# A change to a kernel

A Trainium2 kernel in raw Bass. Each change is traced through the code before it is run; then its result is given, and at the end why.

## The inputs

From the reference program:

~~~python
D_MODEL = 1024
BATCH = 1
SEQ = 1024
DEPTH = 1
N_MEM = 256
EPS = 1e-6
NEG_INF = -1e30
Q_BLOCK = 128
MLA_HEADS = 8
MLA_NOPE = 64
MLA_ROPE = 32
MLA_V = 64
MLA_Q_RANK = 256
MLA_KV_RANK = 128
ROPE_THETA = 10000.0
NSA_HEADS = 8
NSA_KV_GROUPS = 2
NSA_HD = 64
CMP_LEN = 32
CMP_STRIDE = 16
CMP_HIDDEN = 128
SLC_LEN = 64
SLC_TOPK = 16
WIN = 512
FORCE_SCORE = 1e9
REL_BUCKETS = 32
REL_MAX_EXACT = 16
REL_MAX_DIST = 512
MEM_HEADS = 4
MEM_HD = 64
N_EXPERTS = 32
TOP_K = 4
D_FF = 1024
SWIGLU_LIMIT = 7.0
SWIGLU_ALPHA = 1.702
MOE_BLOCK = 128
D_MIX = MLA_HEADS * MLA_V + NSA_HEADS * NSA_HD
IN_SPLIT_SIZES = (MLA_Q_RANK, MLA_KV_RANK, MLA_ROPE, NSA_HEADS * NSA_HD) + (NSA_KV_GROUPS * NSA_HD,) * 6 + (3 * NSA_HEADS,)
IN_COLS = sum(IN_SPLIT_SIZES)
kernel_name = "hymba_mla_nsa_t5bias_memxattn_gptoss_moe"
~~~

The reference program's inputs, by name, type and shape:

~~~text
x: float32 [1, 1024, 1024]
mem: float32 [1, 256, 1024]
g_attn_norm: float32 [1, 1024]
w_in: float32 [1, 1024, 1720]
g_cq: float32 [1, 256]
w_uq: float32 [1, 256, 768]
g_ckv: float32 [1, 128]
w_ukv: float32 [1, 128, 1024]
g_q_mla: float32 [1, 96]
g_k_mla: float32 [1, 96]
cmp_k_pos: float32 [1, 32, 64]
cmp_k_w1: float32 [1, 32, 64, 128]
cmp_k_w2: float32 [1, 128, 64]
cmp_v_pos: float32 [1, 32, 64]
cmp_v_w1: float32 [1, 32, 64, 128]
cmp_v_w2: float32 [1, 128, 64]
g_q_nsa: float32 [1, 64]
g_k_nsa: float32 [1, 64]
rel_table: float32 [32, 8]
g_out_mla: float32 [1, 512]
g_out_nsa: float32 [1, 512]
w_out: float32 [1, 1024, 1024]
g_mem_norm: float32 [1, 1024]
g_mem_src: float32 [1, 1024]
w_mq: float32 [1, 1024, 256]
w_mkv: float32 [1, 1024, 512]
g_mq: float32 [1, 64]
g_mk: float32 [1, 64]
w_mo: float32 [1, 256, 1024]
g_moe_norm: float32 [1, 1024]
router_w: float32 [1, 1024, 32]
router_b: float32 [1, 32]
w_gate_up: float32 [1, 32, 1024, 2048]
b_gate_up: float32 [1, 32, 2048]
w_down: float32 [1, 32, 1024, 1024]
b_down: float32 [1, 32, 1024]
~~~

## The kernel

This version passes the check below. Parts that the changes do not touch are left out, as marked.

~~~python
from contextlib import ExitStack
import numpy as np
import concourse.bass as bass
from concourse import mybir
F32 = mybir.dt.float32
U32 = mybir.dt.uint32
I32 = mybir.dt.int32
ALU = mybir.AluOpType
ACT = mybir.ActivationFunctionType
AX = mybir.AxisListType
P = 128
D = 1024
# ... lines 13 to 27 left out
NE, TOPK, FF = 32, 4, 1024
LIMIT, ALPHA = 7.0, 1.702
# ... lines 30 to 37 left out
CAP = S
CREDIT = 16
def give_credit(eng, sems):
    for s in sems:
        eng.sem_inc(s, CREDIT)
class Chain:
    def __init__(self, eng, sem, turn=0, per=0):
        self.eng, self.sem, self.base, self.per, self.n = eng, sem, turn * per, per, 0
    def __call__(self, ins):
        ins.then_inc(self.sem, 1)
        self.n += 1
        self.eng.wait_ge(self.sem, CREDIT + self.base + self.n)
# ... lines 50 to 53 left out
def hold(eng, sem):
    eng.sem_inc(sem)
class Env:
    pass
def add_tools(nc, e, ctx):
    e.sb = lambda n, s, d=F32: ctx.enter_context(nc.sbuf_tensor(n, s, d))
    e.sems, e.plain_sems = [], []
    def sem(name):
        e.sems.append(nc.alloc_semaphore(name=name))
        return e.sems[-1]
# ... lines 64 to 71 left out
    e.sem = sem
    e.ps = ctx.enter_context(nc.psum_tensor("ps" + str(nc.next_id()), [P, 8, 512], F32))
    return e.sb, e.sem, e.ps
def stage_setup(nc, e):
    with ExitStack() as ctx:
        sb, sem, ps = add_tools(nc, e, ctx)
# ... lines 78 to 82 left out
        s_in, s_tab, s_rows, s_rowsum = sem("u_in"), sem("u_table"), sem("u_rows"), sem("u_row_done")
        s_out = sem("u_rev_stored")
        with nc.Block() as block:
            @block.gpsimd
            def _(pool):
                give_credit(pool, e.sems)
            @block.sync
            def _(sp):
# ... lines 91 to 99 left out
            def _(dve):
                dve.memset(table[:, :], 0.0).then_inc(s_tab, 1)
                dve.wait_ge(s_in, CREDIT + 16 * 4)
                for k, neg in enumerate((negrow, negwin)):
                    dve.wait_ge(s_rows, CREDIT + k + 1)
                    dve.tensor_tensor(rev[:, k, :].rearrange("h (c n) -> h c n", c=3), ps[0:HN + 1, 0:3, 0:REV // 3],
                                      neg[:, :].rearrange("h (c n) -> h c n", c=3), ALU.add).then_inc(s_rowsum, 1)
            @block.tensor
            def _(pe):
# ... lines 109 to 116 left out
def stage_project(nc, e):
    with ExitStack() as ctx:
        sb, sem, ps = add_tools(nc, e, ctx)
# ... lines 120 to 153 left out
        s_w, s_ssq, s_std, s_xn, s_xT, s_hT = (sem("a_" + n) for n in ("weights", "ssq", "std", "xn", "xT", "hT"))
        s_pr, s_prA, s_prD, s_st1, s_std1, s_cn, s_cT, s_cTd = (sem("a_" + n) for n in ("proj", "projA", "projD", "st1", "std1", "cn", "cT", "cTd"))
        s_up, s_upA, s_upD, s_st2, s_std2, s_nq, s_qk, s_gt = (sem("a_" + n) for n in ("up", "upA", "upD", "st2", "std2", "nq", "qk", "gates"))
        s_oT, s_oTA, s_oTD, s_st, s_dch, s_ach = (sem("a_" + n) for n in ("outT", "outTA", "outTD", "stored", "dve_chain", "act_chain"))
        s_qkg, s_ra, s_ro, s_eps = sem("a_qkg"), sem("a_ra"), sem("a_ro"), sem("a_eps")
        s_x, s_trig = e.dma_sem("a_x"), e.dma_sem("a_trig")
        DVE_A = 17
        with nc.Block() as block:
            @block.gpsimd
            def _(pool):
# ... lines 164 to 174 left out
            def _(sp):
# ... lines 176 to 219 left out
            def _(act):
                act.wait_ge(s_w, CREDIT + 16 * 28)
                act.wait_ge(s_eps, CREDIT + 1)
                with act.Fori(0, NT // 2) as u:
# ... lines 224 to 226 left out
                    for b in range(2):
# ... lines 228 to 231 left out
                        act.activation(st[b][:, 1:2], st[b][:, 0:1], ACT.Sqrt, bias=eps[:, 0:1], scale=1.0 / D).then_inc(s_std, 1)
# ... lines 233 to 237 left out
                    for b in range(2):
                        t = 2 * u + b
                        act.wait_ge(s_st1, CREDIT + t + 1)
                        act.activation(st1[b][:, :], st1[b][:, :], ACT.Sqrt, bias=eps[:, 0:1]).then_inc(s_std1, 1)
# ... lines 242 to 247 left out
                    for b in range(2):
                        t = 2 * u + b
                        act.wait_ge(s_st2, CREDIT + t + 1)
                        act.activation(st2[b][:, :], st2[b][:, :], ACT.Sqrt, bias=eps[:, 0:1], scale=1.0 / QK).then_inc(s_std2, 1)
# ... lines 252 to 261 left out
            def _(dve):
                dve.memset(eps[:, :], EPS).then_inc(s_eps, 1)
                dve.wait_ge(s_w, CREDIT + 16 * 28)
                with dve.Fori(0, NT // 2) as u:
# ... lines 266 to 312 left out
                    for b in range(2):
# ... lines 314 to 321 left out
                        dve.tensor_reduce(st2[b][:, :], sqk, AX.X, ALU.add).then_inc(s_st2, 1)
                    for b in range(2):
# ... lines 324 to 338 left out
                        dve.tensor_tensor(x2, ra[b][:, 2, :, :], ra[b][:, 3, :, :], ALU.add).then_inc(s_qk, 1)
# ... lines 340 to 346 left out
            def _(pe):
# ... lines 348 to 396 left out
def stage_compress(nc, e):
    with ExitStack() as ctx:
        sb, sem, ps = add_tools(nc, e, ctx)
# ... lines 400 to 414 left out
        s_in, s_ps, s_dv, s_act, s_out = (sem("c_" + n) for n in ("in", "pe", "dve", "act", "stored"))
        with nc.Block() as block:
            @block.gpsimd
            def _(pool):
                give_credit(pool, e.sems)
            @block.sync
            def _(sp):
# ... lines 422 to 435 left out
            def _(pe):
# ... lines 437 to 458 left out
            def _(act):
# ... lines 460 to 463 left out
                act.activation(st[:, :], st[:, :], ACT.Sqrt, bias=eps[0:NCMP, 0:1], scale=1.0 / HD).then_inc(s_act, 1)
            @block.vector
            def _(dve):
# ... lines 467 to 491 left out
def stage_attend(nc, e):
# ... lines 493 to 507 left out
    with ExitStack() as ctx:
        sb, sem, ps = add_tools(nc, e, ctx)
# ... lines 510 to 549 left out
        with nc.Block() as block:
            @block.gpsimd
            def _(pool):
                pool.memset(sc[:, :, :, :], 0.0).then_inc(s_set, 1)
            @block.sync
            def _(sp):
# ... lines 556 to 600 left out
            def _(pe):
                def scores(u):
# ... lines 603 to 609 left out
                    for piece, c0, w in pieces(u):
                        if piece >= 2:
                            pe.wait_ge(s_m, 2 * (piece - 1))
                        for h in range(2):
                            half = slice(h * HD, (h + 1) * HD)
                            out = ps[:, 2 * (piece % 2) + h, 0:w]
                            cols = slice(lo + c0, lo + c0 + w)
# ... lines 617 to 633 left out
                def values(u):
# ... lines 635 to 641 left out
                    for n, t in enumerate(ts):
                        for h in range(2):
                            out = ps[h * VD:(h + 1) * VD, 6 + u % 2, 0:P]
                            cols = slice(n * P, (n + 1) * P)
# ... lines 646 to 672 left out
            def copy_probs(eng, u, h, g):
                n = len(tiles(*UNITS[u][1:]))
                w = P * (min(n, 4 * g + 4) - 4 * g)
                eng.wait_ge(s_t[h], TURNS[u] + g + 1)
                if u >= 2:
                    eng.wait_ge(s_o, u - 1)
                return pT[:, u % 2, h, 512 * g:512 * g + w], ps[:, 4 + h, 0:w]
            @block.scalar
            def _(act):
# ... lines 682 to 708 left out
            def _(dve):
# ... lines 710 to 714 left out
                def peak(u, c):
# ... lines 716 to 721 left out
                    piece, c0, w = pieces(u)[c]
                    for h in range(2):
                        dve.wait_ge(s_s, 2 * piece + h + 1)
                        if c:
                            dve.wait_ge(s_m, 2 * (piece - 1) + h + 1)
                        elif u >= DEPTH:
                            dve.wait_ge(s_t[h], TURNS[u - DEPTH + 1])
                        dve.tensor_tensor_reduce(sc[:, k, h, c0:c0 + w], ps[:, 2 * (piece % 2) + h, 0:w], bias_of(u, h, c0, w), -1.0,
                                                 nm[:, k, h, c - 1:c] if c else 3.0e38, ALU.add, ALU.min, nm[:, k, h, c:c + 1]).then_inc(s_m, 1)
# ... lines 731 to 738 left out
                def finish(u):
# ... lines 740 to 752 left out
                    else:
                        dve.scalar_tensor_tensor(y[:, hp % 2, q, 0, :], O[:, 0, :], co[:, k, 0:1], y[:, hp % 2, q, 0, :], ALU.mult, ALU.add)
                        dve.scalar_tensor_tensor(y[:, hp % 2, q, 1, :], O[:, 1, :], co[:, k, 1:2], y[:, hp % 2, q, 1, :], ALU.mult, ALU.add).then_inc(s_y, 1)
# ... lines 756 to 773 left out
def stage_memory(nc, e):
    with ExitStack() as ctx:
        sb, sem, ps = add_tools(nc, e, ctx)
# ... lines 777 to 785 left out
        none = sb("none", [P, 2 * NE * CAP // P], U32)
        s_in, s_pe, s_act, s_dv, s_z, s_k = (sem("m_" + n) for n in ("in", "pe", "act", "dve", "rows_unused", "key"))
        with nc.Block() as block:
            @block.sync
            def _(sp):
# ... lines 791 to 796 left out
                sp.dma_start(e.d_tok.rearrange("(p n) o -> p (n o)", p=P), none[:, :]).then_inc(s_z, 16)
                sp.wait_ge(s_z, CREDIT + 17)
            @block.gpsimd
            def _(pool):
                give_credit(pool, e.sems)
                pool.memset(none[:, :], NOBODY).then_inc(s_z, 1)
            @block.scalar
            def _(act):
                act.wait_ge(s_in, CREDIT + 80)
                for i in range(MT):
# ... lines 807 to 809 left out
                    act.activation(st[:, 1:2], st[:, 0:1], ACT.Sqrt, bias=eps[:, 0:1], scale=1.0 / D).then_inc(s_act, 1)
                    act.wait_ge(s_dv, CREDIT + 7 * i + 5)
                    act.activation(sk[:, :], sk[:, :], ACT.Sqrt, bias=eps[:, 0:1], scale=1.0 / MHD).then_inc(s_act, 1)
            @block.vector
            def _(dve):
# ... lines 815 to 844 left out
            def _(pe):
# ... lines 846 to 859 left out
def stage_mix(nc, e):
    with ExitStack() as ctx:
        sb, sem, ps = add_tools(nc, e, ctx)
        NX = NT
        ident, before, ones = sb("ident_x", [P, P]), sb("before", [P, P]), sb("ones", [P, P])
# ... lines 865 to 884 left out
        s_first, s_wout, s_rest, s_set = sem("x_first"), sem("x_wout"), sem("x_rest"), sem("x_set")
        s_y, s_x = [sem(f"x_y{i}") for i in range(2)], [sem(f"x_x{i}") for i in range(NX)]
        s_h3st = [sem(f"x_h3_stored{i}") for i in range(2)]
        s_sc, s_dv, s_ak = e.dma_sem("x_scattered"), sem("x_dve"), sem("x_act")
        m = {n: sem("x_m_" + n) for n in ("yn yT yTd o1 x1 h2 h2T h2Td q qsum qd qT qTd s mx p pT pTc O on oT oTd mo x2 h3 h3T h3Td lg gx g4 "
# ... lines 890 to 895 left out
        with nc.Block() as block:
            @block.sync
            def _(sp):
# ... lines 899 to 931 left out
            def _(pool):
# ... lines 933 to 943 left out
            def _(act):
# ... lines 945 to 949 left out
                def ssy(k):
# ... lines 951 to 953 left out
                    act.activation(sy[:, k, :], sy[:, k, :], ACT.Sqrt, bias=eps[:, 0:1], scale=1.0 / 512).then_inc(m["ssy"], 1)
                act.wait_ge(s_set, C + 2)
                ssy(0)
                for t in range(NT + DEEP - 1):
                    a, b, c, d = tiles_of(t)
                    if b is not None:
                        act.wait_ge(m["qsum"], C + b + 1)
                        act.activation(sq4[:, b, :], sq4[:, b, :], ACT.Sqrt, bias=eps[:, 0:1], scale=1.0 / MHD).then_inc(m["qn"], 1)
                    if t + 1 < NT:
                        ssy(t + 1)
                    if d is not None:
                        act.wait_ge(m["gx"], C + d + 1)
                        act.activation(g4[:, d, :], m8[:, d, 0:TOPK], ACT.Exp, bias=gs[:, d, 0:1], accum_out=gs[:, d, 1:2]).then_inc(m["g4"], 1)
                    if a is not None:
                        act.wait_ge(m["x1"], C + a + 1)
                        step(act.activation(junk[:, :], x[:, a % NX, :], ACT.Square, accum_out=s1[:, a:a + 1]))
                        act.activation(s1[:, a:a + 1], s1[:, a:a + 1], ACT.Sqrt, bias=eps[:, 0:1], scale=1.0 / D).then_inc(m["ss1"], 1)
# ... lines 971 to 975 left out
                    if c is not None:
                        act.wait_ge(m["x2"], C + c + 1)
                        step(act.activation(junk[:, :], x[:, c % NX, :], ACT.Square, accum_out=s2[:, c:c + 1]))
                        act.activation(s2[:, c:c + 1], s2[:, c:c + 1], ACT.Sqrt, bias=eps[:, 0:1], scale=1.0 / D).then_inc(m["ss2"], 1)
            @block.vector
            def _(dve):
# ... lines 982 to 986 left out
                def wait(name, k, per=1):
                    dve.wait_ge(m[name], C + per * (k + 1))
# ... lines 989 to 1005 left out
                for t in range(NT + DEEP - 1):
# ... lines 1007 to 1010 left out
                    if b is not None:
# ... lines 1012 to 1014 left out
                        dve.tensor_reduce(sq4[:, b, :], qsq[:, :, :], AX.X, ALU.add).then_inc(m["qsum"], 1)
# ... lines 1016 to 1040 left out
                    if d is not None:
# ... lines 1042 to 1045 left out
                        dve.tensor_reduce(gm[:, :], tmp[:, :, :].rearrange("p k e -> p e k"), AX.X, ALU.add).then_inc(m["msk"], 1)
                    if t + 1 < NT:
                        normed_y(t + 1)
                    if a is not None:
                        wait("o1", a)
                        dve.wait_ge(s_x[a % NX], C + 16 * (a // NX + 1))
                        dve.tensor_tensor(halves(x[:, a % NX, :]), ps[:, 2:4, :], halves(x[:, a % NX, :]), ALU.add).then_inc(m["x1"], 1)
# ... lines 1053 to 1076 left out
                    if d is not None:
                        wait("bd", d)
                        dve.tensor_tensor(halves(x[:, d % NX, :]), ps[:, 2:4, :], halves(x[:, d % NX, :]), ALU.add).then_inc(m["x3"], 1)
                    if c is not None:
                        wait("mo", c)
                        dve.tensor_tensor(halves(x[:, c % NX, :]), ps[:, 0:2, :], halves(x[:, c % NX, :]), ALU.add).then_inc(m["x2"], 1)
# ... lines 1083 to 1093 left out
            def _(pe):
                def wait(name, k, per=1):
                    if k is not None and k >= 0:
                        pe.wait_ge(m[name], C + per * (min(k, NT - 1) + 1))
# ... lines 1098 to 1101 left out
                def project(src, w, cols, bank, n=KD):
                    for k in range(n):
                        mm = pe.matmul(ps[:, bank, 0:cols.stop - cols.start], src[:, k, :], w[:, k, cols], start=(k == 0), stop=(k == n - 1))
                    return mm
                pe.wait_ge(s_first, C + 16 * N_FIRST)
                for t in range(NT + DEEP - 1):
# ... lines 1108 to 1112 left out
                    if b is not None:
# ... lines 1114 to 1117 left out
                        project(h2T, w_mq, slice(0, MH * MHD), 6).then_inc(m["q"], 1)
# ... lines 1119 to 1122 left out
                    if a is not None:
# ... lines 1124 to 1128 left out
                        project(yT, w_out, slice(0, 512), 2)
                    if d is not None:
                        wait("h3Td", d)
                        wait("gmT", d - 1)
                        project(h3T, rw, slice(0, NE), 7).then_inc(m["lg"], 1)
# ... lines 1134 to 1145 left out
                    if a is not None:
                        project(yT, w_out, slice(512, 1024), 3).then_inc(m["o1"], 1)
# ... lines 1148 to 1159 left out
                    if b is not None:
# ... lines 1161 to 1163 left out
                        for j in range(MH):
                            r = slice(MHD * (j % 2), MHD * (j % 2 + 1))
# ... lines 1166 to 1179 left out
                    if c is not None:
                        wait("oTd", c)
                        wait("pTc", c)
                        project(oT, w_mo, slice(0, 512), 0, n=2)
                        project(oT, w_mo, slice(512, 1024), 1, n=2).then_inc(m["mo"], 1)
# ... lines 1185 to 1188 left out
def stage_plan(nc, e):
    with ExitStack() as ctx:
        sb, sem, ps = add_tools(nc, e, ctx)
# ... lines 1192 to 1196 left out
        s_in, s_dv, s_out = sem("p_in"), sem("p_dve"), sem("p_out")
        with nc.Block() as block:
            @block.gpsimd
            def _(pool):
                give_credit(pool, e.sems)
            @block.sync
            def _(sp):
# ... lines 1204 to 1212 left out
            def _(dve):
# ... lines 1214 to 1223 left out
                for k in range(1, CAP // PASS):
                    step(dve.tensor_scalar(a[:, :], cnt[:, :], float(k * PASS), None, ALU.is_gt))
                    step(dve.tensor_tensor(npas[:, :], npas[:, :], a[:, :], ALU.add))
                step(dve.tensor_tensor_scan(ends[:, :], ones[:, :], npas[:, :], 0.0, ALU.mult, ALU.add))
                step(dve.tensor_scalar(done[:, :], ends[:, :], pidx[:, 0:1], None, ALU.is_le))
                step(dve.tensor_reduce(r[:, 0:1], done[:, :], AX.X, ALU.add))
                step(dve.tensor_tensor(a[:, :], done[:, :], npas[:, :], ALU.mult))
                step(dve.tensor_reduce(r[:, 1:2], a[:, :], AX.X, ALU.add))
# ... lines 1232 to 1235 left out
                step(dve.tensor_reduce(r[:, 3:4], a[:, :], AX.X, ALU.add))
# ... lines 1237 to 1239 left out
                step(dve.scalar_tensor_tensor(r[:, 5:6], r[:, 4:5], float(CAP), r[:, 2:3], ALU.mult, ALU.add))
# ... lines 1241 to 1243 left out
                step(dve.tensor_reduce(r[:, 7:10], steps[:, 1:4, :], AX.X, ALU.add))
                step(dve.tensor_copy(plan[:, :], r[:, 4:12]))
def stage_experts(nc, e):
    with ExitStack() as ctx:
        sb, sem, ps = add_tools(nc, e, ctx)
        NCH = 4
        JD = FF // P
        CF = FF // NCH
        FULL, HALF, QUARTER = P, P // 2, P // 4
        ident = sb("ident_e", [P, P])
        wg = sb("wg", [P, NCH, KD, 512])
        wd = sb("wd", [P, NCH, 2, D])
        src, dst = sb("src", [P, 2, 2], U32), sb("dst", [P, 2, 2], U32)
        xg, xT = sb("xg", [P, 2, D]), sb("xT_e", [P, KD, PASS])
        bias = sb("bias", [P, 2 * FF])
        gu, gg, ss, uu, vv = sb("gu", [P, 2 * CF]), sb("gg", [P, CF]), sb("ss", [P, CF]), sb("uu", [P, CF]), sb("vv", [P, CF])
        aa = sb("aa", [P, 7, CF])
        aT = sb("aT", [P, JD, PASS])
        ys = sb("ys_e", [P, 2, D])
        s_id, s_src, s_dst, s_xT, s_xTc, s_xset = (sem("e_" + n) for n in
            ("ident", "source_rows", "target_rows", "rowsT", "rowsT_copied", "rows_set"))
# ... lines 1265 to 1277 stand in the diff
        ACT_BANK = {"q": (2,), "g": (2, 4), "h": (3, 7), "f": (6, 7, 6, 7)}
        ARMS = {64: "h", 96: "qh", 128: "f", 160: "qf", 192: "hf", 224: "qhf", 256: "ghf"}
        def rows_left(eng, i):
            return eng.value_load(e.plan[0:1, bass.ds(8 * i + 2, 1)], min_val=0, max_val=CAP)
        def expert(eng, i):
            return eng.value_load(e.plan[0:1, bass.ds(8 * i, 1)], min_val=0, max_val=NE - 1)
        def first_slot(eng, i):
            return eng.value_load(e.plan[0:1, bass.ds(8 * i + 1, 1)], min_val=0, max_val=NE * CAP - PASS)
        def flag(eng, i, n):
            return eng.value_load(e.plan[0:1, bass.ds(8 * i + 3 + n, 1)], min_val=0, max_val=1)
        def by_rows(eng, n, body, sizes=tuple(sorted(ARMS))):
            if len(sizes) == 1:
                body(sizes[0])
                return
            half = len(sizes) // 2
            with eng.If(n > sizes[half - 1]):
# ... lines 1294 to 1307 stand in the diff
                sp.dma_start(ident[:, :], e.c_ident).then_inc(s_id, 16)
                with sp.Fori(0, NPASS) as i:
                    n = rows_left(sp, i)
                    ex = expert(sp, i)
                    with sp.If(n > 0):
                        one = bass.ds(ex, 1)
                        for c in range(NCH):
                            sp.wait_ge(s_gu["h"], CREDIT + 2 * i + c // 2 + 1 - 2)
                            hold(sp, e.sp_passed)
                            sp.wait_ge(s_gu["f"], CREDIT + 4 * i + c + 1 - 4)
                            hold(sp, e.sp_passed)
                            sp.dma_start(wg[:, c, :, :], e.w_gate_up[0][one, :, c * 512:(c + 1) * 512].rearrange("o (k p) n -> p (o k) n", p=P)).then_inc(s_wg[c], 16)
                        for k in "qghf":
                            sp.wait_ge(s_rd[k], CREDIT + SEG[k][2] * i)
                            hold(sp, e.sp_passed)
                        sp.dma_start(bias[:, :], e.b_gate_up[0][one, :].rearrange("o n -> (o n)").partition_broadcast(P)).then_inc(s_bias, 16)
                        for c in range(NCH):
                            for b in range(2):
                                sp.wait_ge(s_down[b], CREDIT + NCH * i + c + 1 - NCH)
                                hold(sp, e.sp_passed)
                            sp.dma_start(wd[:, c, :, :], e.w_down[0][one, c * 256:(c + 1) * 256, :].rearrange("o (p k) n -> p (o k) n", p=P)).then_inc(s_wd[c], 16)
                    with sp.Else():
                        sp.sem_inc(s_all)
# ... lines 1331 to 1337 left out
            def _(pool):
                give_credit(pool, e.sems)
                def gather(i):
                    pool.wait_ge(s_src, CREDIT + 16 * i + 16)
                    hold(pool, e.pool_passed)
                    pool.wait_ge(s_xT, CREDIT + 4 * i)
                    hold(pool, e.pool_passed)
# ... lines 1345 to 1350 left out
                with pool.Fori(0, NPASS) as i:
                    n = rows_left(pool, i)
                    with pool.If(n > 0):
                        gather(i + 1)
                        pool.wait_ge(s_dst, CREDIT + 16 * i + 16)
                        hold(pool, e.pool_passed)
                        pool.wait_ge(s_y, CREDIT + 2 * i + 2)
                        hold(pool, e.pool_passed)
# ... lines 1359 to 1362 left out
                        pool.sem_inc(s_sd)
                        pool.sem_inc(s_all)
            @block.scalar
            def _(act):
                def sources(i, slot):
                    act.dma_start(src[:, :, :], e.d_tok[bass.ds(slot, PASS), :].rearrange("(b p) o -> p b o", p=P)).then_inc(s_src, 16)
                def copy_rows(i, moves):
                    for k in range(4):
                        act.wait_ge(s_xT, CREDIT + 4 * i + k + 1)
                        for s in "hf":
                            act.wait_ge(s_gu[s], CREDIT + SEG[s][2] * i)
# ... lines 1374 to 1376 left out
                def next_rows(i, n):
                    with act.If(n > P):
                        with act.If(n > P + P // 4):
                            copy_rows(i, [(0, 0, PASS)])
                        with act.Else():
                            copy_rows(i, [(0, 0, P), (P, 192, P // 4)])
                    with act.Else():
                        with act.If(n > 3 * P // 4):
                            copy_rows(i, [(0, 0, P)])
                        with act.Else():
                            copy_rows(i, [(0, P, 3 * P // 4)])
                def copy_act(i, k, j):
                    kind, t0, per = SEG[k]
                    act.wait_ge(s_aT[k], CREDIT + per * i + j + 1)
                    groups = P // kind
                    out = aT[:, 2 * j * groups:2 * (j + 1) * groups, t0:t0 + kind].rearrange("p (g f) n -> p f g n", f=2)
                    act.activation(out, ps[:, ACT_BANK[k][j], 0:2 * P].rearrange("p (f g n) -> p f g n", f=2, n=kind), ACT.Copy).then_inc(s_aTc[k], 1)
                with nc.allow_non_contiguous_dma("row numbers"):
                    sources(0, first_slot(act, 0))
                    next_rows(0, rows_left(act, 0))
                    with act.Fori(0, NPASS) as i:
                        n, after = rows_left(act, i), rows_left(act, i + 1)
                        with act.If(n > 0):
                            act.wait_ge(s_x, 32 * i + 32)
                            hold(act, e.act_passed)
                            sources(i + 1, first_slot(act, i + 1))
                            act.wait_ge(s_sd, CREDIT + i)
# ... lines 1404 to 1428 stand in the diff
                act.wait_ge(s_out, 16 * NT)
            @block.vector
            def _(dve):
                dve.memset(aT[:, :, :], 0.0).then_inc(s_xset, 1)
                dve.memset(ys[:, :, :], 0.0).then_inc(s_xset, 1)
                dve.wait_ge(s_xset, CREDIT + 3)
                with dve.Fori(0, NPASS) as i:
                    n = rows_left(dve, i)
# ... lines 1437 to 1470 stand in the diff
                                    done = dve.tensor_copy(ys[0:P // 2, b, h * 512:(h + 1) * 512], ps[h * P // 2:(h + 1) * P // 2, bank, :])
                            else:
                                done = dve.tensor_copy(ys[:, b, :].rearrange("p (c n) -> p c n", c=2), ps[:, bank:bank + 2, :])
                            done.then_inc(s_y, add)
                        def evict(rows):
                            dve.wait_ge(s_sd, CREDIT + i)
                            first = "f" in ARMS[rows]
                            if first:
                                dve.wait_ge(s_down[0], CREDIT + NCH * i + NCH)
                                take(0, 2, 1 if len(ARMS[rows]) > 1 else 2)
                            if ARMS[rows] != "f":
                                dve.wait_ge(s_down[1], CREDIT + NCH * i + NCH)
                                take(int(first), 4, 1 if first else 2, halves=rows in (64, 160, 192))
                        by_rows(dve, n, evict)
                for t in range(NT):
                    yr = wg[:, t % NCH, :, :].rearrange("p (k c) n -> p k (c n)", k=TOPK)
                    dve.wait_ge(s_yr[t % NCH], 16 * (t // NCH + 1))
                    for k in range(TOPK):
                        if TOPK * t + k:
                            dve.wait_ge(s_sum, TOPK * t + k)
                        dve.scalar_tensor_tensor(e.x3[:, t, :], yr[:, k, :], e.g4[:, t, k:k + 1], e.x3[:, t, :], ALU.mult, ALU.add).then_inc(s_sum, 1)
                    dve.wait_ge(s_sum, TOPK * t + TOPK)
                    dve.sem_inc(s_free)
            @block.tensor
            def _(pe):
                def turn_rows(i, nb, busy=None):
                    pe.wait_ge(s_x, 32 * i + 32)
                    for k in range(4):
                        pe.wait_ge(s_xTc, CREDIT + 4 * i + max(k - 1, 0))
                        if k == 1 and busy is not None:
                            pe.wait_ge(s_aTc["f"], busy)
                        for kk in range(2):
                            for b in range(nb):
                                c = 2 * k + kk
                                mm = pe.transpose(ps[:, 7 - k % 2, kk * PASS + b * P:kk * PASS + (b + 1) * P], xg[:, b, c * P:(c + 1) * P], ident[:, :])
                        mm.then_inc(s_xT, 1)
                def turn_act(k, j):
                    for f in range(2):
                        mm = pe.transpose(ps[:, ACT_BANK[k][j], f * P:(f + 1) * P], aa[:, AA[k][j], f::2], ident[:, :])
                    mm.then_inc(s_aT[k], 1)
                pe.wait_ge(s_id, CREDIT + 16)
                turn_rows(0, 2)
                with pe.Fori(0, NPASS) as i:
                    n, after = rows_left(pe, i), rows_left(pe, i + 1)
# ... lines 1515 to 1521 stand in the diff
                            kind, t0, per = SEG[k]
                            groups = P // kind
                            for c in range(j * groups, (j + 1) * groups):
                                loaded(c)
                            for kk in range(KD):
                                for g in range(groups):
                                    mm = pe.matmul(ps[g * kind:(g + 1) * kind, BANK[k][j], :], xT[:, kk, t0:t0 + kind], wg[:, j * groups + g, kk, :],
                                                   start=(kk == 0), stop=(kk == KD - 1))
                            mm.then_inc(s_gu[k], 1)
                        def none(k):
                            pe.sem_inc(s_gu[k], SEG[k][2])
                            pe.sem_inc(s_aT[k], SEG[k][2])
                        with pe.If(hasq > 0):
                            unit("q", 0)
                        with pe.Else():
                            none("q")
                        with pe.If(hasg > 0):
                            unit("g", 0)
                            unit("g", 1)
                        with pe.Else():
                            none("g")
                        with pe.If(hash_ > 0):
                            pe.wait_ge(s_rd["g"], CREDIT + 2 * i + 1)
                            unit("h", 0)
                            pe.wait_ge(s_rd["g"], CREDIT + 2 * i + 2)
                            pe.wait_ge(s_rd["q"], CREDIT + i + 1)
                            unit("h", 1)
                        with pe.Else():
                            none("h")
                        with pe.If(n > 3 * P // 4):
                            for j in range(4):
                                if j == 0:
                                    pe.wait_ge(s_rd["h"], CREDIT + 2 * i + 1)
                                elif j == 1:
                                    pe.wait_ge(s_rd["h"], CREDIT + 2 * i + 2)
                                    pe.wait_ge(s_rd["q"], CREDIT + i + 1)
                                else:
                                    pe.wait_ge(s_rd["f"], CREDIT + 4 * i + j - 1)
                                unit("f", j)
                                if j:
                                    pe.wait_ge(s_a["f"], CREDIT + 4 * i + j)
                                    if j == 3:
                                        pe.wait_ge(s_aTc["f"], CREDIT + 4 * i + 1)
                                    turn_act("f", j - 1)
                        with pe.Else():
                            none("f")
                        pe.wait_ge(s_y, CREDIT + 2 * i)
                        hold(pe, e.pe_passed)
                        with pe.If(hasq > 0):
                            pe.wait_ge(s_a["q"], CREDIT + i + 1)
                            turn_act("q", 0)
                        with pe.If(hasg > 0):
                            for j in range(2):
                                pe.wait_ge(s_a["g"], CREDIT + 2 * i + j + 1)
                                turn_act("g", j)
                        with pe.If(hash_ > 0):
                            pe.wait_ge(s_a["h"], CREDIT + 2 * i + 1)
                            turn_act("h", 0)
                        pe.wait_ge(s_aTc["f"], CREDIT + 4 * i + 2)
                        hold(pe, e.pe_passed)
                        with pe.If(after > P):
                            turn_rows(i + 1, 2, CREDIT + 4 * i + 3)
                        with pe.Else():
                            turn_rows(i + 1, 1, CREDIT + 4 * i + 3)
                        pe.wait_ge(s_aTc["f"], CREDIT + 4 * i + 3)
                        hold(pe, e.pe_passed)
                        for k, have in (("q", 1), ("g", 2), ("h", 1)):
                            pe.wait_ge(s_aTc[k], CREDIT + SEG[k][2] * i + have)
                            hold(pe, e.pe_passed)
                        def last_turn(k, j):
                            pe.wait_ge(s_a[k], CREDIT + SEG[k][2] * i + SEG[k][2])
                            pe.wait_ge(s_xTc, CREDIT + 4 * i + 4 + 3)
                            turn_act(k, j)
                            pe.wait_ge(s_aTc[k], CREDIT + SEG[k][2] * i + SEG[k][2])
# ... lines 1596 to 1605 left out
                        def half(t0, turn):
                            r = P // 2
                            for c in range(NCH):
# ... lines 1609 to 1611 left out
                                for j in (2 * c, 2 * c + 1):
                                    for h in range(2):
                                        mm = pe.matmul(ps[h * r:(h + 1) * r, 4, :], aT[:, j, t0:t0 + r], wd[:, c, j % 2, h * 512:(h + 1) * 512],
                                                       start=(j == 0), stop=(j == JD - 1))
                                mm.then_inc(s_down[1], 1)
                        with pe.If(n > 3 * P // 4):
                            whole(0, ("f", 3))
                        with pe.Else():
                            pe.sem_inc(s_down[0], NCH)
                        with pe.If(hash_ > 0):
                            with pe.If(hasq + hasg > 0):
                                whole(1, ("h", 1))
                            with pe.Else():
                                half(128, ("h", 1))
                        with pe.Else():
                            with pe.If(hasq > 0):
                                half(192, None)
                            with pe.Else():
                                pe.sem_inc(s_down[1], NCH)
def program(nc, e):
    with ExitStack() as ctx:
# ... lines 1633 to 1637 left out
        e.pe_passed = e.act_passed = e.dve_passed = e.pool_passed = e.sp_passed = ctx.enter_context(nc.semaphore("passed"))
        d = lambda n, s, t=F32: nc.dram_tensor(n, s, t, kind="Internal").ap()
# ... lines 1640 to 1713 left out
~~~

## The check

Each version is built for the chip and then run in the instruction-level simulator with its race detector on. The run must end, and the outputs must be finite and agree with the reference within bounds. A version can fail by a data race, a semaphore race, a deadlock, NaN or inf, wrong values, a read of memory that it has not written, or a refusal by the build. The simulator fills memory that was never written with NaN and refuses most reads of bytes that still belong to an earlier tile. The race detector takes semaphore waits and drains, with what follows from them, as order. Queue order serves between TensorE's matmuls and transposes, except in the row-tile case below; on another engine it does not order a compute instruction's write after an earlier compute instruction's read, whatever the distance. It also counts as data races, when nothing orders them, two engines on one PSUM bank and 32-partition quadrant, reads included; two matmuls from different row tiles of one tiling mode into one bank and quadrant; and two Pool instructions in which different Q7 cores both read or both write the same 16 partitions, the cores being counted from each operand's start partition. A wait on an engine's compute instruction covers its earlier compute instructions. Most reads of SBUF or PSUM bytes last written under another tensor's name are refused, padding included.

## Change 1, to the kernel above

~~~diff
--- before.py
+++ after.py
@@ -1265,13 +1265,13 @@
         s_x, s_st = e.dma_sem("e_rows"), e.dma_sem("e_stored")
         s_wg = [sem(f"e_wg{c}") for c in range(NCH)]
         s_wd = [sem(f"e_wd{c}") for c in range(NCH)]
-        s_bias, s_g, s_u, s_v, s_sig = (sem("e_" + n) for n in ("bias", "gate", "up", "product", "sigmoid"))
-        s_gu, s_rd, s_a, s_aT, s_aTc = ({k: sem(f"e_{n}_{k}") for k in "qghf"} for n in ("gate_up", "gate_up_read", "act", "actT", "actT_copied"))
+        s_bias = sem("e_bias")
+        s_gu, s_rd, s_g, s_u, s_v, s_sig, s_a, s_aT, s_aTc = ({k: sem(f"e_{n}_{k}") for k in "qghf"} for n in
+            ("gate_up", "gate_up_read", "gate", "up", "product", "sigmoid", "act", "actT", "actT_copied"))
         s_down = [sem(f"e_down{b}") for b in range(2)]
         s_y, s_sd = sem("e_y"), sem("e_scatter_done")
         s_all = e.dma_sem("e_all_scattered")
         s_yr, s_sum, s_free, s_out = [e.dma_sem(f"f_in{b}") for b in range(NCH)], e.dma_sem("f_sum"), e.dma_sem("f_read"), e.dma_sem("f_stored")
-        U = 8
         SEG = {"q": (P // 4, 192, 1), "g": (P // 2, 192, 2), "h": (P // 2, 128, 2), "f": (P, 0, 4)}
         BANK = {"q": (1,), "g": (0, 1), "h": (0, 1), "f": (0, 1, 0, 1)}
         AA = {"q": (4,), "g": (5, 6), "h": (2, 3), "f": (0, 1, 0, 1)}
@@ -1294,14 +1294,8 @@
                 by_rows(eng, n, body, sizes[half:])
             with eng.Else():
                 by_rows(eng, n, body, sizes[:half])
-        def units(rows):
-            return [(k, j) for k in ARMS[rows] for j in range(SEG[k][2])]
-        def absent(rows):
-            return [k for k in "qghf" if k not in ARMS[rows]]
-        def upto(rows, m):
-            return U if m == len(units(rows)) - 1 else m + 1
-        def count(rows, m):
-            return U - m if m == len(units(rows)) - 1 else 1
+        def flags(eng, i):
+            return [flag(eng, i, f) for f in range(3)]
         with nc.Block() as block:
             @block.sync
             def _(sp):
@@ -1404,25 +1398,46 @@
                             hold(act, e.act_passed)
                             slot = first_slot(act, i)
                             act.dma_start(dst[:, :, :], e.d_tok[bass.ds(slot, PASS), :].rearrange("(b p) o -> p b o", p=P)).then_inc(s_dst, 16)
-                            def sigmoids(rows):
-                                for k in absent(rows):
-                                    act.sem_inc(s_aTc[k], SEG[k][2])
-                                for m, (k, j) in enumerate(units(rows)):
-                                    act.wait_ge(s_g, CREDIT + U * i + upto(rows, m))
-                                    act.activation(ss[:, :], gg[:, :], ACT.Sigmoid, scale=ALPHA).then_inc(s_sig, count(rows, m))
-                                    if k == "f" and j:
+                            hasq, hasg, hash_ = flags(act, i)
+                            def sigmoid(k, j):
+                                act.wait_ge(s_g[k], CREDIT + SEG[k][2] * i + j + 1)
+                                act.activation(ss[:, :], gg[:, :], ACT.Sigmoid, scale=ALPHA).then_inc(s_sig[k], 1)
+                            def none(k):
+                                act.sem_inc(s_sig[k], SEG[k][2])
+                                act.sem_inc(s_aTc[k], SEG[k][2])
+                            with act.If(hasq > 0):
+                                sigmoid("q", 0)
+                            with act.Else():
+                                none("q")
+                            with act.If(hasg > 0):
+                                for j in range(2):
+                                    sigmoid("g", j)
+                            with act.Else():
+                                none("g")
+                            with act.If(hash_ > 0):
+                                for j in range(2):
+                                    sigmoid("h", j)
+                            with act.Else():
+                                none("h")
+                            with act.If(n > 3 * P // 4):
+                                for j in range(4):
+                                    sigmoid("f", j)
+                                    if j:
                                         copy_act(i, "f", j - 1)
-                                for k, j in (("q", 0), ("g", 0), ("g", 1), ("h", 0)):
-                                    if k in ARMS[rows]:
-                                        copy_act(i, k, j)
-                            by_rows(act, n, sigmoids)
+                            with act.Else():
+                                none("f")
+                            with act.If(hasq > 0):
+                                copy_act(i, "q", 0)
+                            with act.If(hasg > 0):
+                                copy_act(i, "g", 0)
+                                copy_act(i, "g", 1)
+                            with act.If(hash_ > 0):
+                                copy_act(i, "h", 0)
                             next_rows(i + 1, after)
-                            def last_copies(rows):
-                                if "f" in ARMS[rows]:
-                                    copy_act(i, "f", 3)
-                                if "h" in ARMS[rows]:
-                                    copy_act(i, "h", 1)
-                            by_rows(act, n, last_copies)
+                            with act.If(n > 3 * P // 4):
+                                copy_act(i, "f", 3)
+                            with act.If(hash_ > 0):
+                                copy_act(i, "h", 1)
                 for t in range(NT):
                     act.wait_ge(s_sum, TOPK * t + TOPK)
                     act.dma_start(e.out[0, t * P:(t + 1) * P, :], e.x3[:, t, :]).then_inc(s_out, 16)
@@ -1437,34 +1452,49 @@
                     with dve.If(n > 0):
                         dve.wait_ge(s_bias, CREDIT + 16 * i + 16)
                         hold(dve, e.dve_passed)
-                        def activate(rows):
-                            for k in absent(rows):
-                                dve.sem_inc(s_rd[k], SEG[k][2])
-                                dve.sem_inc(s_a[k], SEG[k][2])
-                            for m, (k, j) in enumerate(units(rows)):
-                                def wait(s):
-                                    dve.wait_ge(s, CREDIT + U * i + upto(rows, m))
-                                add = count(rows, m)
-                                kind, t0, per = SEG[k]
-                                groups = P // kind
-                                dve.wait_ge(s_gu[k], CREDIT + per * i + j + 1)
-                                for g in range(groups):
-                                    part = slice(g * kind, (g + 1) * kind)
-                                    cols = slice((j * groups + g) * 512, (j * groups + g + 1) * 512)
-                                    read = dve.tensor_tensor(gu[part, :], ps[part, BANK[k][j], :], bias[part, cols], ALU.add)
-                                read.then_inc(s_rd[k], 1)
-                                dve.wait_ge(s_rd[k], CREDIT + per * i + j + 1)
-                                dve.tensor_scalar(gg[:, :], gu[:, 0::2], LIMIT, None, ALU.min).then_inc(s_g, add)
-                                dve.tensor_scalar(uu[:, :], gu[:, 1::2], LIMIT, -LIMIT, ALU.min, ALU.max).then_inc(s_u, add)
-                                wait(s_g)
-                                wait(s_u)
-                                dve.scalar_tensor_tensor(vv[:, :], uu[:, :], 1.0, gg[:, :], ALU.add, ALU.mult).then_inc(s_v, add)
-                                wait(s_v)
-                                wait(s_sig)
-                                dve.tensor_tensor(aa[:, AA[k][j], :], vv[:, :], ss[:, :], ALU.mult).then_inc(s_a[k], 1)
-                                if m < len(units(rows)) - 1:
-                                    dve.wait_ge(s_a[k], CREDIT + per * i + j + 1)
-                        by_rows(dve, n, activate)
+                        hasq, hasg, hash_ = flags(dve, i)
+                        def activate(k, j):
+                            kind, t0, per = SEG[k]
+                            groups = P // kind
+                            dve.wait_ge(s_gu[k], CREDIT + per * i + j + 1)
+                            for g in range(groups):
+                                part = slice(g * kind, (g + 1) * kind)
+                                cols = slice((j * groups + g) * 512, (j * groups + g + 1) * 512)
+                                read = dve.tensor_tensor(gu[part, :], ps[part, BANK[k][j], :], bias[part, cols], ALU.add)
+                            read.then_inc(s_rd[k], 1)
+                            dve.wait_ge(s_rd[k], CREDIT + per * i + j + 1)
+                            dve.tensor_scalar(gg[:, :], gu[:, 0::2], LIMIT, None, ALU.min).then_inc(s_g[k], 1)
+                            dve.tensor_scalar(uu[:, :], gu[:, 1::2], LIMIT, -LIMIT, ALU.min, ALU.max).then_inc(s_u[k], 1)
+                            dve.wait_ge(s_g[k], CREDIT + per * i + j + 1)
+                            dve.wait_ge(s_u[k], CREDIT + per * i + j + 1)
+                            dve.scalar_tensor_tensor(vv[:, :], uu[:, :], 1.0, gg[:, :], ALU.add, ALU.mult).then_inc(s_v[k], 1)
+                            dve.wait_ge(s_v[k], CREDIT + per * i + j + 1)
+                            dve.wait_ge(s_sig[k], CREDIT + per * i + j + 1)
+                            dve.tensor_tensor(aa[:, AA[k][j], :], vv[:, :], ss[:, :], ALU.mult).then_inc(s_a[k], 1)
+                            dve.wait_ge(s_a[k], CREDIT + per * i + j + 1)
+                        def piece(k):
+                            for j in range(SEG[k][2]):
+                                activate(k, j)
+                            hold(dve, e.dve_passed)
+                        def none(k):
+                            for s in (s_rd[k], s_a[k], s_g[k], s_u[k], s_v[k]):
+                                dve.sem_inc(s, SEG[k][2])
+                        with dve.If(hasq > 0):
+                            piece("q")
+                        with dve.Else():
+                            none("q")
+                        with dve.If(hasg > 0):
+                            piece("g")
+                        with dve.Else():
+                            none("g")
+                        with dve.If(hash_ > 0):
+                            piece("h")
+                        with dve.Else():
+                            none("h")
+                        with dve.If(n > 3 * P // 4):
+                            piece("f")
+                        with dve.Else():
+                            none("f")
                         def take(b, bank, add, halves=False):
                             if halves:
                                 for h in range(2):
@@ -1515,7 +1545,7 @@
                     with pe.If(n > 0):
                         pe.wait_ge(s_xTc, CREDIT + 4 * i + 4)
                         hold(pe, e.pe_passed)
-                        hasq, hasg, hash_ = (flag(pe, i, f) for f in range(3))
+                        hasq, hasg, hash_ = flags(pe, i)
                         def loaded(c):
                             pe.wait_ge(s_wg[c], CREDIT + 16 * i + 16)
                         def unit(k, j):
~~~

### Trace

1. The hunks, in order.
   - Hunk 1: `s_g, s_u, s_v, s_sig` become dictionaries over "qghf", 16 semaphores in place of 4; `s_bias` stays single; `U` goes.
   - Hunk 2: `units`, `absent`, `upto`, `count` go; `flags` returns three loaded flags.
   - Hunk 3 (ACT): the `by_rows` sigmoids become four If/Else pieces, and the last copies two Ifs. Touches `gg`, `ss`, `aT`, banks of ACT_BANK, `s_g`, `s_sig`, `s_aTc`.
   - Hunk 4 (DVE): `activate` becomes per piece, with `none(k)` and `hold`. Touches `gu gg uu vv aa`, banks 0 and 1, `s_rd s_a s_g s_u s_v`.
   - Hunk 5 (PE): the generator of flags becomes `flags(pe, i)`.

2. Names and numbers. The new semaphores come from `sem("e_...")`, which appends to `e.sems`, and `give_credit(pool, e.sems)` raises them by 16. Sum: formerly 5 + 5·4 = 25, now 1 + 9·4 = 37, so 12 more. The printed stages hold a few dozen each, and `stage_mix` has a long list too, against the 256 semaphores on the core, of which some are reserved (the Trainium skill, architecture overview). The release lines in `add_tools` are left out; the rough total over all stages is likely near 220. This is a small residual doubt. Removed names: `U`, `units`, `absent`, `upto`, `count`. Every printed use was in the replaced blocks; `evict` uses only `ARMS` and `by_rows`.

3. Do the flags select the same pieces as ARMS? n ≤ 64: h; ≤ 96: qh; ≤ 128: f; ≤ 160: qf; ≤ 192: hf; ≤ 224: qhf; ≤ 256: ghf. Piece f is present exactly above 96, and `n > 3 * P // 4` is n > 96. For q, g and h, `flag` reads plan words 3, 4 and 5; `plan` copies r[4:12], so those are r[7:10], the reduce over `steps[:, 1:4, :]`. PE already chooses its units by these same words, and its increments of `s_gu` had to agree with the DVE arms. DVE and ACT now read the same words, and the order q, g, h, f equals the order inside each ARMS string. The lines that fill `steps` are left out; agreement with PE is what counts for this change.

4. Counts, pass i = 0. With n = 70 (qh), PE runs unit q0, then none("g"), h0, h1, none("f"). DVE: q0 waits `s_gu["q"]` 17, increments `s_rd`, `s_g`, `s_u`, `s_v`, `s_a` of q to 17; none("g") gives 18 on the g set; h0 and h1 give 17 and 18; none("f") gives 20. ACT: sigmoid q waits `s_g["q"]` 17 and sets `s_sig["q"]` 17; none("g") 18; h 17 and 18; none("f") 20. Pass 1 thresholds start at 16 + per·1: 17, 18, 18, 20. They fit. A middle pass i = 20 with piece f: base 16 + 80 = 96, waits 97 to 100, ends at 100 = base of pass 21. In the last active pass the same formula holds, and passes with n = 0 do not enter. Every key gets exactly SEG[k][2] per active pass from each of its incrementing engines.

5. Can a wait be met by the wrong increment? A `none` raises a key by `per` in one step, and a present piece waits for base + j + 1, above what earlier passes left. `s_g["f"]` at 96 needs the tensor_scalar of j = 0 to reach 97. Closed.

6. Can an increment for pass i + 1 overtake a wait of pass i? For `s_g[k]`, ACT's wait precedes its sigmoid, and DVE waits `s_sig[k]` before going on. For `s_sig[k]`, ACT's `none(k)` in pass i + 1 comes after `act.wait_ge(s_sd, CREDIT + i)` with that pass's i, which follows the previous scatter, hence `s_y`, `s_down`, `last_turn`, and the `s_a` increments that follow DVE's `s_sig` waits. `s_aTc` falls under the same chain: PE waits for the copies before its last down matmuls. For `s_rd[k]`, SP waits for it, holds, then loads the bias; DVE waits `s_bias` first. `s_u` and `s_v` are used by DVE alone. Closed.

7. Can a sequencer `sem_inc` on DVE run ahead of an unfinished engine increment on the same key? Each unit ends with waits on `s_rd`, `s_g`, `s_u`, `s_v` and `s_a` at its own count, the last unit included; formerly the last `s_a` wait was missing. Nothing is in flight when `none` runs. Closed.

8. Data hazards over the shared rows.
   - `gu`: written after the previous `s_g` and `s_u` waits. The q piece makes four writes on 32-partition parts, and the reads wait for `s_rd`, attached to the last; an in-order completion covers the earlier three.
   - `gg`: rewritten by the next unit, after its readers finished: vector by `s_v`, sigmoid by `s_sig`. `uu`: by `s_v`.
   - `vv` and `ss`: rewritten after `s_a`. ACT's next sigmoid waits `s_g` of the next unit, even of another key; that increment comes after DVE's `s_a` wait of the previous one. At a piece boundary the wait sits before `hold(dve, e.dve_passed)`, in the same branch, so it is not lost at the join. The Vector page of the Trainium skill says that the drain does not make a read after write safe; each pair here has a wait.
   - `aa`: f uses slots 0, 1, 0, 1. The j = 2 write follows `s_gu["f"]` base + 3, whose matmul is behind `turn_act("f", 0)` on PE, where matmuls complete in program order. Closed.

9. Banks 0 and 1. Case qf: f1 writes bank 1 after `s_rd["q"]` and `s_rd["h"]` base + 2. The latter comes from none("h") on DVE, now issued after piece q. Case ghf: h0 and h1 wait `s_rd["g"]`, f0 and f1 wait `s_rd["h"]`. Case f: all preceding keys are raised by `none` before piece f. Pass to pass: `last_turn` needs the full `s_a`, so the reads are over.

10. Deadlock: the `none` increments used to come all at the start and now stand in piece order. Does anyone need one early? PE needs `s_rd["g"]` for h, yet g precedes h on DVE. PE's `pe.wait_ge(s_aTc["f"], CREDIT + 4 * i + 2)` comes after the turns of q, g and h0. Case qh: ACT reaches none("f") after sigmoid h1, which needs DVE h1 and PE unit h1, issued before PE's tail. ACT then copies q after PE's turn q, which needs `s_a["q"]`. PE later waits `s_aTc["q"]`, and ACT's copy of h0 needs turn h0, which PE did before waiting. Closed.

11. Piece f by hand: ACT sigmoid f0, sigmoid f1, copy f0 (needs turn f0, after unit f1 and `s_a` base + 1), sigmoid f2, copy f1 (turn f1, after unit f2), sigmoid f3, copy f2 (turn f2 after unit f3 and `s_aTc["f"]` base + 1, already given). No cycle. `next_rows` follows, then copy f3 and h1. PE's `last_turn` waits `s_xTc` for all row copies, which ACT finishes before them. For ghf, `whole(0, ("f", 3))` turns f3 first and h1 later; ACT copies in that order.

12. Operands and registers. No instruction has a new operand shape or memory; Sigmoid and Copy were already interleaved. ACT and DVE each load three more values per pass, PE already holds n, after and three flags. The allocator's limit is not printed. `e.dve_passed` gains up to three increments per pass and is only a hold target on the printed lines.

13. Weighing. The riskiest new access is ACT's `ss` write at a piece boundary; it is closed by `dve.wait_ge(s_a[k], CREDIT + per * i + j + 1)` ahead of the next `s_g` increment. The moved `none` increments close no cycle, and the counts balance. What remains is resources: semaphores and registers. The forecast is that the version passes.

Verdict before the run: it passes the check (chance of passing: 84 in 100).

### Result

The version passed the check.

## Why change 1 passed

A near version failed with a semaphore race:

~~~text
SemaphoreRace: DVE (I-12310) waits for semaphore $123 e_sigmoid >= 21, which can be met by Activation (I-11853) (incremented it to 21) and also by Activation (I-11893) (incremented it to 25): on hardware the wait may pass after either.
~~~

From that version to this one (the hunks that bear on the fault; one other is left out):

~~~diff
--- before.py
+++ after.py
@@ -1266,11 +1266,11 @@
         s_wg = [sem(f"e_wg{c}") for c in range(NCH)]
         s_wd = [sem(f"e_wd{c}") for c in range(NCH)]
-        s_bias, s_g, s_u, s_v, s_sig = (sem("e_" + n) for n in ("bias", "gate", "up", "product", "sigmoid"))
-        s_gu, s_rd, s_a, s_aT, s_aTc = ({k: sem(f"e_{n}_{k}") for k in "qghf"} for n in ("gate_up", "gate_up_read", "act", "actT", "actT_copied"))
+        s_bias = sem("e_bias")
+        s_gu, s_rd, s_g, s_u, s_v, s_sig, s_a, s_aT, s_aTc = ({k: sem(f"e_{n}_{k}") for k in "qghf"} for n in
+            ("gate_up", "gate_up_read", "gate", "up", "product", "sigmoid", "act", "actT", "actT_copied"))
         s_down = [sem(f"e_down{b}") for b in range(2)]
         s_y, s_sd = sem("e_y"), sem("e_scatter_done")
         s_all = e.dma_sem("e_all_scattered")
         s_yr, s_sum, s_free, s_out = [e.dma_sem(f"f_in{b}") for b in range(NCH)], e.dma_sem("f_sum"), e.dma_sem("f_read"), e.dma_sem("f_stored")
-        U = 9
         SEG = {"q": (P // 4, 192, 1), "g": (P // 2, 192, 2), "h": (P // 2, 128, 2), "f": (P, 0, 4)}
         BANK = {"q": (1,), "g": (0, 1), "h": (0, 1), "f": (0, 1, 0, 1)}
@@ -1297,6 +1297,4 @@
         def flags(eng, i):
             return [flag(eng, i, f) for f in range(3)]
-        def place(k, j):
-            return {"q": 0, "g": 1, "h": 3, "f": 5}[k] + j + 1
         with nc.Block() as block:
             @block.sync
@@ -1403,8 +1401,8 @@
                             hasq, hasg, hash_ = flags(act, i)
                             def sigmoid(k, j):
-                                act.wait_ge(s_g, CREDIT + U * i + place(k, j))
-                                act.activation(ss[:, :], gg[:, :], ACT.Sigmoid, scale=ALPHA).then_inc(s_sig, 1)
+                                act.wait_ge(s_g[k], CREDIT + SEG[k][2] * i + j + 1)
+                                act.activation(ss[:, :], gg[:, :], ACT.Sigmoid, scale=ALPHA).then_inc(s_sig[k], 1)
                             def none(k):
-                                act.sem_inc(s_sig, SEG[k][2])
+                                act.sem_inc(s_sig[k], SEG[k][2])
                                 act.sem_inc(s_aTc[k], SEG[k][2])
                             with act.If(hasq > 0):
@@ -1466,11 +1464,11 @@
                             read.then_inc(s_rd[k], 1)
                             dve.wait_ge(s_rd[k], CREDIT + per * i + j + 1)
-                            dve.tensor_scalar(gg[:, :], gu[:, 0::2], LIMIT, None, ALU.min).then_inc(s_g, 1)
-                            dve.tensor_scalar(uu[:, :], gu[:, 1::2], LIMIT, -LIMIT, ALU.min, ALU.max).then_inc(s_u, 1)
-                            dve.wait_ge(s_g, CREDIT + U * i + place(k, j))
-                            dve.wait_ge(s_u, CREDIT + U * i + place(k, j))
-                            dve.scalar_tensor_tensor(vv[:, :], uu[:, :], 1.0, gg[:, :], ALU.add, ALU.mult).then_inc(s_v, 1)
-                            dve.wait_ge(s_v, CREDIT + U * i + place(k, j))
-                            dve.wait_ge(s_sig, CREDIT + U * i + place(k, j))
+                            dve.tensor_scalar(gg[:, :], gu[:, 0::2], LIMIT, None, ALU.min).then_inc(s_g[k], 1)
+                            dve.tensor_scalar(uu[:, :], gu[:, 1::2], LIMIT, -LIMIT, ALU.min, ALU.max).then_inc(s_u[k], 1)
+                            dve.wait_ge(s_g[k], CREDIT + per * i + j + 1)
+                            dve.wait_ge(s_u[k], CREDIT + per * i + j + 1)
+                            dve.scalar_tensor_tensor(vv[:, :], uu[:, :], 1.0, gg[:, :], ALU.add, ALU.mult).then_inc(s_v[k], 1)
+                            dve.wait_ge(s_v[k], CREDIT + per * i + j + 1)
+                            dve.wait_ge(s_sig[k], CREDIT + per * i + j + 1)
                             dve.tensor_tensor(aa[:, AA[k][j], :], vv[:, :], ss[:, :], ALU.mult).then_inc(s_a[k], 1)
                             dve.wait_ge(s_a[k], CREDIT + per * i + j + 1)
~~~

The weak place is ACT's `none(k)`, which raises `s_sig` with a bare `act.sem_inc` that waits for neither the preceding sigmoid nor DVE. In the near version `s_sig` was one semaphore. `place("h", 1)` is 3 + 1 + 1 = 5, so in pass 0 DVE waited for 16 + 5 = 21. The second h sigmoid likely took it to 21, and `none("f")` then added 4, giving 25: the two values in the message. No wait stood between them. If the 4 lands first, 20 + 4 = 24 also meets 21, and DVE may multiply by an unfinished `ss`.

The rule behind the message: a wait must not be one that an increment it does not count can meet, unless that increment is ordered after the wait or after the increments that the wait counts. The Trainium skill's PSUM page gives the chip side: the sequencer waits only for dispatch of earlier instructions, not for their completion.

Here `act.sem_inc(s_sig[k], SEG[k][2])` touches only the key of an absent piece. The wait `dve.wait_ge(s_sig[k], CREDIT + per * i + j + 1)` is made only for a present one, so the 4 goes to the f key while DVE waits on the h key. Across passes, `act.wait_ge(s_sd, CREDIT + i)` orders ACT behind the previous pass. The kernel before the change put the surplus on the last sigmoid through `count(rows, m)`.

The trace in hindsight. The forecast was right. Steps 5 and 6 decided it: counts per key, and the `s_sd` chain between passes. Step 7 asked about a bare increment overtaking an engine's only for DVE; the near failure lay on ACT, and the final ranking left it out.

Step 2 is false: "The printed stages hold a few dozen each". `stage_project` has 34, but `stage_memory` prints 6, `stage_compress` 5 and `stage_plan` 3. Its "near 220" was a guess over left-out lines.

Step 11 is false: "`last_turn` waits `s_xTc` for all row copies". `CREDIT + 4 * i + 4 + 3` covers three of the next pass's four.

Steps 3 and 12 rested partly on left-out lines. The pass settles the doubts over semaphores and registers.

To carry over. When fixed-order If/Else branches replace per-case code, check each bare `sem_inc` in an Else against earlier engine increments of the same semaphore. If a waiter's threshold can be met by either, it needs separate semaphores, an ordering wait or drain, or the surplus put on the last engine increment itself, as the kernel before the change did.
